# A change to a kernel

A Trainium2 kernel in raw Bass. Each change is traced through the code before it is run; then its result is given, and at the end why.

## The inputs

From the reference program:

~~~python
D_MODEL = 1024
BATCH = 1
SEQ = 256
DEPTH = 1
D_MIX = D_MODEL
ATTN_HEAD_DIM = 64
ATTN_HEADS = (D_MIX // 2) // ATTN_HEAD_DIM
ATTN_WIDTH = ATTN_HEADS * ATTN_HEAD_DIM
DILATED_PATTERNS = ((128, 1), (512, 4), (2048, 16))
ALIBI_MAX_BIAS = 8.0
HGRN_KEY_DIM = 128
HGRN_VAL_DIM = 128
HGRN_HEADS = (D_MIX - ATTN_WIDTH) // HGRN_VAL_DIM
HGRN_WIDTH = HGRN_HEADS * HGRN_VAL_DIM
HGRN_FDIM = HGRN_HEADS * HGRN_KEY_DIM
HGRN_CHUNK = 64
IN_SPLITS = (ATTN_WIDTH, ATTN_WIDTH, ATTN_WIDTH, HGRN_FDIM, HGRN_FDIM, HGRN_FDIM, HGRN_WIDTH, HGRN_WIDTH)
D_IN = 3 * ATTN_WIDTH + 3 * HGRN_FDIM + 2 * HGRN_WIDTH
N_EXPERTS = 16
CAPACITY_FACTOR = 2
D_FF_EXPERT = D_MODEL
NORM_EPS = 1e-6
NEG_INF = -1e30
HEAD_DIM = 64
D_RWKV = D_MODEL // 2
RWKV_HEADS = D_RWKV // HEAD_DIM
DECAY_LORA = 64
ICL_LORA = 64
GATE_LORA = 128
RWKV_GN_EPS = 64e-5
D_MOBA = D_MODEL // 2
MOBA_HEADS = D_MOBA // HEAD_DIM
MOBA_BLOCK = 256
MOBA_TOPK = 3
MOBA_Q_CHUNK = 32
D_SSM = D_MODEL // 2
def setup_inputs(seed=0):
    out = dict(first_inputs(seed))
    for name, value in second_inputs(seed + 1).items():
        if name != "x":
            out[name + "_2"] = value
    return out
def setup_inputs(seed=0):
    import zlib
    import numpy as np
    out = dict(_drawn_inputs(seed))
    spreads = {}
    factors = {'attn_q_norm_w': 5.498,
     'attn_k_norm_w': 5.786,
     'hgrn_lb_fwd': 4.572,
     'hgrn_lb_bwd': 6.532,
     'hgrn_out_norm_w': 3.288,
     'norm2_w': 2.838,
     'rwkv_w2_2': 5.016,
     'rwkv_a0_2': 8.0,
     'rwkv_k_k_2': 37.032,
     'rwkv_k_a_2': 5.346,
     'rwkv_ln_w_2': 34.56,
     'rwkv_ln_b_2': 64.0,
     'ssm_a_re_2': 200.0,
     'ssm_glu_b_2': 58.331,
     'gate_b_2': 4.498,
     'router_group_b_2': 19.154,
     'router_expert_b_2': 17.732,
     'ln2_b_2': 2.735,
     'ssm_a_im_2': 53.736,
     'ssm_b_re_2': 57.872,
     'ssm_b_im_2': 64.0,
     'ssm_c_re_2': 64.0,
     'ssm_c_im_2': 64.0,
     'ssm_log_dt_2': 46.176}
    for name, (base, spread) in spreads.items():
        noise = np.random.default_rng([zlib.crc32(name.encode()), seed]).standard_normal(out[name].shape)
        drawn = base * np.exp(spread * noise) if base else spread * noise
        out[name] = jnp.asarray(drawn.astype(out[name].dtype))
    for name, factor in factors.items():
        out[name] = (out[name] * factor).astype(out[name].dtype)
    return out
~~~

## The kernel

This version passes the check below. Parts that the changes do not touch are left out, as marked.

~~~python
from contextlib import ExitStack
import numpy as np
import concourse.bass as bass
from concourse import mybir
F32 = mybir.dt.float32
ALU = mybir.AluOpType
ACT = mybir.ActivationFunctionType
AXX = mybir.AxisListType.X
P = 128
SEQ = 256
NT = SEQ // P
DM = 1024
KD = DM // P
HEADS, HD = 8, 64
HW = HEADS * HD
GH = 4
E1, CAP, FF1 = 16, 32, 1024
E2, FF2 = 32, 256
NG, EPG = 4, 8
NSLOT = 2 * SEQ
# ... lines 21 to 25 left out
RMS_EPS, LN_EPS, GN_EPS = 1e-6, 1e-5, 64e-5
DEEPNORM_ALPHA = 2 ** 0.25
LOW = 5
def shape_constants():
    parts, at = [], {}
    def put(name, a):
        a = np.asarray(a, np.float32).reshape(P, -1)
        at[name] = (sum(x.shape[1] for x in parts), a.shape[1])
# ... lines 34 to 68 left out
SHARED = {
    "b2_turned": ("n1_turned", 4), "pu_product": ("p1_product", 6), "ssm_b_turned": ("p2_product", 4),
    "ssm_driven": ("da_turned", 4), "pr_product": ("da_scores", 8), "ssm_emitted": ("da_probs_turned", 8),
    "pm_product": ("da_weighed", 8), "pg_product": ("hg_level_used", 16), "rw_lora_out": ("hg_o", 2),
    "rw_cum": ("hg_turned", 2), "rw_turned": ("o1_product", 4), "rw_products": ("n2_turned", 4),
    "rw_W": ("r_logits", 2), "rw_DW": ("r_aff_turned", 1), "rw_WD": ("r_slots_turned", 1),
    "rw_xv": ("r_gathered", 10), "rw_x1": ("r_gated_turned", 4), "b2_T": ("n1_ms", 1),
    "pu_out0": ("n1_rows", 2), "ssm_bT": ("n1_T", 4), "ssm_rotated": ("p1_out0", 6),
    "ssm_scanned": ("da_ms", 1), "ssm_y": ("da_rows", 2), "ssm_gelu_inner": ("p2_out0", 4),
    "ssm_gelu": ("da_T", 4), "pg_out0": ("da_biased", 8), "glu_out": ("da_max", 8),
# ... lines 79 to 92 stand in the diff
    "m2_turned": ("pg_product", 4), "m2_down": ("rw_lora_out", 3), "m2_combined": ("rw_cum", 1),
    "l1_mean": ("b2_T", 4), "l1_var": ("pu_out0", 1), "l1_out": ("ssm_bT", 1), "x2_T": ("ssm_rotated", 8),
    "r2_gmax": ("ssm_scanned", 8), "r2_emax": ("ssm_y", 4), "r2_chosen": ("ssm_gelu_inner", 1),
# ... lines 96 to 107 left out
        self.parts = parts
        self.tensor, self.vector, self.scalar, self.gpsimd, self.sync = tensor, vector, scalar, gpsimd, sync
        self.done, self.held, self.mag, self.v, self.y = done, held, mag, v, y
def in_parts(tensor, vector, scalar, **other):
# ... lines 112 to 116 left out
    return Stage(tensor=whole(tensor), vector=whole(vector), scalar=whole(scalar),
                 parts=(tensor, vector, scalar), **other)
def take_turns(eng, order, **named):
    programs = {letter: program(eng) for letter, program in named.items()}
    for which in order + "".join(letter * 99 for letter in named):
        next(programs[which], None)
# ... lines 123 to 154 left out
def along(ap, extra, where):
    dims = [list(x) for x in ap.ap]
    dims.insert(where, [0, extra])
    return bass.AP(tensor=ap.tensor, offset=ap.offset, ap=dims)
def two_blocks(nc, D, const_at, stop=99):
    ctx = ExitStack()
    sems = {}
    def inc(name):
        while name in SHARED:
            name = SHARED[name][0]
        if name not in sems:
            sems[name] = ctx.enter_context(nc.semaphore(name))
        return sems[name]
    def count(name, n):
        base, first = 0, name
        while name in SHARED:
            base += SHARED[name][1]
            name = SHARED[name][0]
        return inc(first), n + base
    with ctx:
        TOTAL = 52800
        arena = ctx.enter_context(nc.sbuf_tensor("arena", [P, TOTAL], F32))
        psum = ctx.enter_context(nc.psum_tensor("psum", [P, 8, 512], F32))
# ... lines 178 to 186 left out
        vec, a = {}, 0
# ... lines 188 to 200 left out
            return bass.AP(tensor=D["rows"].tensor, offset=a, ap=[[0, P], [1, b - a]])
# ... lines 202 to 208 left out
        def tiny(n):
            small_used[0] += n
            assert small_used[0] <= 1140, small_used
            return small[:, small_used[0] - n:small_used[0]]
        ident = const("ident")
        begin = ctx.enter_context(nc.sbuf_tensor("begin", [1, E2 + 8], mybir.dt.int32))
        x_sb = cols.take("x", NT * DM).rearrange("p (t d) -> p t d", t=NT)
        def bank(b, n=512):
            return psum[:, b, 0:n]
        def banks(b, n):
            return psum[:, b:b + n, :].rearrange("p b n -> p (b n)")
# ... lines 220 to 256 left out
        def slot(u, k, n):
            return ring[slot_number(u)][:, 0:k * n].rearrange("p (k n) -> p k n", k=k)
        def unit_ready(eng, u):
            loads = sum(slot_number(v) == slot_number(u) for v in range(u + 1))
            eng.wait_ge(*count(f"slot_loaded{slot_number(u)}", 16 * loads))
        def load_unit(sp, u, unit):
            src, k, n = unit
            before = [v for v in range(u) if slot_number(v) == slot_number(u)]
            if before:
                sp.wait_ge(*count("units_used", before[-1] + 1))
# ... lines 267 to 278 left out
        def rms_rows(tag, src, ready, out, scratch):
            ss, sd, rs = tiny(2), tiny(2), tiny(2)
            def scalar(act):
# ... lines 282 to 287 left out
                act.activation(sd, rs, ACT.Sqrt).then_inc(inc(tag + "_sd"), 1)
            def vector(dve):
                dve.wait_ge(*count(tag + "_squares", NT))
                dve.tensor_scalar(rs, ss, 1.0 / DM, RMS_EPS, ALU.mult, ALU.add).then_inc(inc(tag + "_ms"), 1)
# ... lines 292 to 333 left out
        def project(tag, lhs, ready, jobs, lanes=2, v_copy=None, a_copy=None, after=(), places=(0, 1, 2, 3)):
# ... lines 335 to 337 left out
            def tensor(pe):
                pe.wait_ge(*count(*ready))
                for sem, n in after:
                    pe.wait_ge(*count(sem, n))
                finished = 0
                for j, (u, kind, sub, n, kt, out) in enumerate(jobs):
                    w = slot(u, kt, n)
                    unit_ready(pe, u)
                    if j >= n_places:
                        pe.wait_ge(*count(f"{tag}_out{(j - n_places) % lanes}", (j - n_places) // lanes + 1))
# ... lines 348 to 350 left out
                    for o, c in blocks:
                        for k in range(kt):
# ... lines 353 to 358 left out
                            if finished:
                                mm.then_inc(inc("units_used"), 1)
# ... lines 361 to 368 left out
                pe.sem_inc(inc("units_used"), 1)
            def copies(eng, lane, copy):
                for j, (u, kind, sub, n, kt, out) in enumerate(jobs):
                    if j % lanes == lane:
# ... lines 373 to 375 left out
                        copy(eng, out, src).then_inc(inc(f"{tag}_out{lane}"), 1)
                        yield
            return in_parts(tensor, lambda dve: copies(dve, 0, v_copy), lambda act: copies(act, 1, a_copy),
                         done=[(f"{tag}_out{n}", (len(jobs) + lanes - 1 - n) // lanes) for n in range(lanes)])
        mixT = cols.take("mixT", KD * SEQ).rearrange("p (k s) -> p k s", k=KD)
# ... lines 381 to 390 left out
        proj1 = project("p1", hT, ("n1_T", KD // 2), jobs, after=[("hg_sigmoids", 6)], places=(3,), **by_scalar)
        jobs = [(6 + u, "tok", t, 512, KD, ig[:, t, 512 * u:512 * u + 512]) for u in range(2) for t in range(NT)]
        proj2 = project("p2", hT, ("n1_T", KD // 2), jobs, after=[*proj1.done, ("hg_low", 1)], places=(3, 2), **by_scalar)
        def attention(tag, src, inputs_done, out, mask, norm, banks_free=(), qkT=None, out_banks=(7, 7), second_free=()):
# ... lines 395 to 402 left out
            if norm:
                sq = cols.take(tag + "sq", NT * 2 * HW)
                ms, sd = tiny(32), tiny(32)
            def prepare(dve):
# ... lines 407 to 409 left out
                dve.tensor_scalar(ms, ms, 1.0 / HD, RMS_EPS, ALU.mult, ALU.add).then_inc(inc(tag + "_ms"), 1)
# ... lines 411 to 430 left out
            def products(pe):
# ... lines 432 to 434 left out
                for sem, n in (*inputs_done, *banks_free):
                    pe.wait_ge(*count(sem, n))
# ... lines 437 to 453 left out
                def turn(h):
# ... lines 455 to 459 left out
                            mm = pe.transpose(bank(6)[:, k * SEQ + t * P:k * SEQ + (t + 1) * P],
                                              sc[h % 2][:, t, k * P:(k + 1) * P], ident)
                    mm.then_inc(inc(tag + "_probs_turned"), 1)
                def weigh(h):
                    pe.wait_ge(*count(tag + "_probsT", h + 1))
                    if h % 2 == 0 and h >= 4:
                        pe.wait_ge(*count(tag + "_out", h // 2 - 1))
                    if h == 2:
                        for sem, n in second_free:
                            pe.wait_ge(*count(sem, n))
                    o = weighed(h // 2)[64 * (h % 2):64 * (h % 2) + 64]
# ... lines 471 to 484 left out
            def softmax(dve):
# ... lines 486 to 498 left out
                def divide(h):
                    dve.wait_ge(*count(tag + "_exp", h + 1))
                    step(dve.reciprocal(rden[:, 2 * h:2 * h + 2], den[:, 2 * h:2 * h + 2]))
                    dve.tensor_tensor(sc[h % 2], sc[h % 2], along(rden[:, 2 * h:2 * h + 2], SEQ, 2), ALU.mult)\
                       .then_inc(inc(tag + "_probs"), 1)
                def take_out(pair):
                    dve.wait_ge(*count(tag + "_weighed", 2 * pair + 2))
                    dve.tensor_copy(out[:, pair], weighed(pair))\
                       .then_inc(inc(tag + "_out"), 1)
# ... lines 508 to 520 stand in the diff
                    act.activation(sd, ms, ACT.Sqrt).then_inc(inc(tag + "_sd"), 1)
                else:
                    for j in range(4):
# ... lines 524 to 552 left out
        attention1 = attention("da", qkv, proj1.done, mixT[:, 0:4], const("dilated").rearrange("p (t s) -> p t s", t=NT), True,
                               banks_free=[("hg_score_copied", GH)])
        def hgrn():
# ... lines 556 to 562 left out
            low = take("low", LOW * 256)
            near = take("near", 256)
            o_sb = take("o", 1024).rearrange("p (t c) -> p t c", t=NT)
# ... lines 566 to 571 left out
            ms, sd = tiny(8), tiny(8)
# ... lines 573 to 575 left out
            eye, siblings = const("eye32"), const("sibling").rearrange("p (l t) -> p l t", l=LOW)
            g_in = ig[:, :, HW:2 * HW]
# ... lines 578 to 589 left out
            def project_gates(pe):
                pe.wait_ge(*count("n1_T", KD // 2))
                for j in range(6):
# ... lines 593 to 595 left out
                    for e in range(2):
                        c = (2 * (j % 2) + e) * P
                        for k in range(KD):
                            mm = pe.matmul(raw(j)[:, e * SEQ:(e + 1) * SEQ], slot(j // 2, KD, 512)[:, k, c:c + P], hT[:, k],
                                           start=(k == 0), stop=(k == KD - 1))
                            if j in (2, 4) and e == 0 and k == 0:
                                mm.then_inc(inc("units_used"), 1)
                    mm.then_inc(inc("hg_projected"), 1)
                pe.wait_ge(*count("hg_projected", 6))
                pe.sem_inc(inc("units_used"), 1)
# ... lines 606 to 617 left out
            def pairs(act):
# ... lines 619 to 624 left out
                act.wait_ge(*count("hg_level_used", 16))
# ... lines 626 to 628 left out
            def outputs(act):
                act.wait_ge(*count("hg_o", NT))
                act.activation(o_sb, banks(0, 2).rearrange("p (t c) -> p t c", t=NT), ACT.Copy).then_inc(inc("hg_o_copied"), 1)
                yield
                act.wait_ge(*count("hg_ms", 1))
                act.activation(sd, ms, ACT.Sqrt).then_inc(inc("hg_sd"), 1)
                yield
                for sem, n in proj2.done:
                    act.wait_ge(*count(sem, n))
                act.wait_ge(*count("hg_near", 1))
                act.activation(sig.rearrange("p (t c) -> p t c", t=NT), g_in, ACT.Sigmoid).then_inc(inc("hg_gate"), 1)
# ... lines 640 to 677 left out
            def levels(dve):
                step = vchain(dve)
                dve.wait_ge(*count("const_loaded", 32))
                for l in range(7):
                    n = 1 << l
                    for half, number in halves(l):
# ... lines 684 to 689 left out
                        dve.wait_ge(*count("hg_level_used", number))
                        for arr, lower, upper in ((q2, t_b[:, :, 1], t_f[:, :, 0]), (k2, t_f[:, :, 1], t_b[:, :, 0])):
                            for u, other in ((0, lower), (1, upper)):
                                v = arr[:, u, 512 * half:512 * half + 512].rearrange("p (j u i) -> p j u i", u=2, i=n)[:, :, u]
# ... lines 694 to 707 stand in the diff
                dve.wait_ge(*count("hg_score_copied", GH))
                nearv = near.rearrange("p (h s t) -> p h s t", h=GH, s=NT)
                at = [(slice(32 * b, 32 * b + 32), s, s * P + 32 * b) for b in range(4) for s in range(NT)]
                for r, s, c in at:
                    last = dve.tensor_tensor(score[r, :, s, c:c + 32], score[r, :, s, c:c + 32], along(eye[r], GH, 1), ALU.mult)
                step(last)
                for r, s, c in at:
                    last = dve.tensor_tensor(score[r, :, s, c:c + 32], score[r, :, s, c:c + 32], nearv[r, :, s], ALU.add)
                last.then_inc(inc("hg_score"), 1)
            def rows(dve):
                step = vchain(dve)
                dve.wait_ge(*count("hg_o_copied", 1))
# ... lines 720 to 742 stand in the diff
                    for half, number in halves(l):
                        pe.wait_ge(*count("hg_level", number))
                        if l < LOW:
                            pe.wait_ge(*count("hg_k_pairs", number))
                        for h in (2 * half, 2 * half + 1):
                            if l < LOW:
# ... lines 749 to 765 left out
                        mm.then_inc(inc("hg_level_used"), 1)
                        yield
            def products(pe):
# ... lines 769 to 778 left out
                for sem, n in proj2.done:
                    pe.wait_ge(*count(sem, n))
                for j in range(2):
                    for c in (2 * j, 2 * j + 1):
                        for t in range(NT):
# ... lines 784 to 790 stand in the diff
        cols.release("hT", "qkv", "ig", "daqkT", "dasc0", "dasc1", "dapT0", "dapT1", "dasq",
                     "hg_low", "hg_near", "hg_o", "hg_score")
        cols.release("mixT")
        h2 = cols.take("h2", NT * DM, top=True).rearrange("p (t d) -> p t d", t=NT)
        chosen = cols.take("chosen", NT * E1 * CAP, top=True)
# ... lines 796 to 799 left out
        gated_T2 = cols.take("gated_T2", 4 * SEQ).rearrange("p (g s) -> p g s", g=4)
        xin = cols.take("xin", E1 * KD * CAP).rearrange("p (e k c) -> p e k c", e=E1, k=KD)
        FIRST = 4
# ... lines 803 to 826 stand in the diff
                        pe.wait_ge(*count("n2_T", 1))
                    for j in range(4):
# ... lines 829 to 831 left out
                def route(t, ks):
                    pe.wait_ge(*count("n2_T", 2 * t + ks[-1] // 4 + 1))
                    for k in ks:
# ... lines 835 to 858 stand in the diff
                    mm = pe.transpose(bank(1)[0:E1, t * P:(t + 1) * P], aff[:, t], ident)
                mm.then_inc(inc("r_aff_turned"), 1)
                pe.wait_ge(*count("r_slots", 1))
                for t in range(NT):
                    mm = pe.transpose(bank(6)[:, t * E1:(t + 1) * E1], place[0:E1, t * P:(t + 1) * P], ident[0:E1, 0:E1])
                mm.then_inc(inc("r_slots_turned"), 1)
                pe.wait_ge(*count("n2_rows", NT))
# ... lines 866 to 876 left out
            def gather_other(pe, k):
# ... lines 878 to 882 left out
            def take_other(dve, k):
                dve.wait_ge(*count("r_gathered", 2 + k + 1))
                dve.tensor_scalar(xin[:, FIRST:E1, k], bank(6 + k % 2)[:, 0:others].rearrange("p (e c) -> p e c", c=CAP),
                                  vec["norm2_w_by_four"][:, k:k + 1], None, ALU.mult).then_inc(inc("r_xin"), 1)
            def turn_gated(pe, n):
# ... lines 888 to 896 left out
            def copy_gated(act, n):
# ... lines 898 to 900 left out
            def scalar(act):
                def square(n, t, c):
# ... lines 903 to 935 stand in the diff
                    dve.tensor_tensor(part, part, bank(2 * t + c), ALU.add).then_inc(inc("o1_out0"), 1)
                def copy_turned(t, half):
# ... lines 938 to 966 stand in the diff
                dve.tensor_tensor(aff, aff, along(total, E1, 2), ALU.mult).then_inc(inc("r_aff"), 1)
                dve.wait_ge(*count("r_aff_turned", 1))
                w = work[0:E1]
                step(dve.tensor_copy(w, bank(1)[0:E1, 0:SEQ]))
                for _ in range(CAP // 8):
                    step(dve.max(best[0:E1], w))
                    step(dve.match_replace(w, best[0:E1], w, -1.0))
                step(dve.tensor_scalar(picked[0:E1], w, -0.5, None, ALU.is_lt))
                step(dve.tensor_tensor_scan(place[0:E1], ones_row[0:E1], picked[0:E1], 0.0, ALU.mult, ALU.add))
                dve.tensor_tensor(place[0:E1], place[0:E1], picked[0:E1], ALU.mult).then_inc(inc("r_slots"), 1)
# ... lines 977 to 990 left out
            def gate(dve):
                dve.wait_ge(*count("r_gathered", 2 + KD))
                dve.tensor_tensor(gated.rearrange("p (a c) -> p a c", c=CAP), chosen.rearrange("p (a c) -> p a c", c=CAP),
                                  along(aff.rearrange("p t e -> p (t e)"), CAP, 2), ALU.mult).then_inc(inc("r_gated"), 1)
            def gpsimd(pool):
# ... lines 996 to 999 left out
                for h in range(2):
                    for e in range(2):
                        c = slice(CAP * e, CAP * e + CAP)
                        last = pool.tensor_tensor(o[:, :, 1 - h, c], i[:, :, h, c], along(w[:, :, h, e], CAP, 2), ALU.mult)
# ... lines 1004 to 1010 stand in the diff
            hid_T = cols.take("e1_hid_T", 256)
# ... lines 1012 to 1018 stand in the diff
            def sync(sp):
                for e in range(E1):
                    for j, (name, half) in enumerate(weights):
# ... lines 1022 to 1024 left out
                        if slot_number(u) == 6 and u == U_E1 + 6:
                            sp.wait_ge(*count("hg_out", 2))
                            sp.wait_ge(*count("o1_out0", 4))
# ... lines 1028 to 1030 left out
                        if before:
                            sp.wait_ge(*count("units_used", before[-1] + 1))
# ... lines 1033 to 1035 left out
            def tensor(pe):
# ... lines 1037 to 1045 left out
                for e in range(E1):
                    u = U_E1 + 6 * e
                    for which, (ps, sem) in enumerate(((gate_ps, "e1_gate"), (up_ps, "e1_up"))):
                        for half in range(2):
# ... lines 1050 to 1053 left out
                            for j in range(4):
                                k = 4 * half + j
                                for n in range(2):
                                    mm = pe.matmul(ps[32 * n:32 * n + 32], xin[:, e, k], w[:, j, 512 * n:512 * n + 512],
                                                   start=(k == 0), stop=(k == KD - 1))
                                    if k == 0 and n == 0 and (which or e % 4):
                                        mm.then_inc(inc("units_used"), 1)
                                    if k == 3 and n == 1:
                                        mm.then_inc(inc("units_used"), 1)
                        mm.then_inc(inc(sem), 1)
# ... lines 1064 to 1071 left out
                    for c in range(4):
                        mm = pe.matmul(turned_ps[:, 64 * c:64 * c + 64], by_four[:, c], ident[0:64, 0:64],
                                       start=True, stop=True)
                        if c == 0:
                            mm.then_inc(inc("units_used"), 1)
                    mm.then_inc(inc("e1_turned"), 1)
                    pe.wait_ge(*count("e1_hid_T", e + 1))
                    for half in range(2):
                        unit_ready(pe, u + 4 + half)
                        w = slot(u + 4 + half, 4, DM)
                        for j in range(4):
                            for n in range(2):
                                at = 32 * ((e + 2 * n) % 4)
# ... lines 1085 to 1087 left out
                        mm.then_inc(inc("units_used" if half == 0 else "e1_down"), 1)
                    if e == 3:
                        turn_gated(pe, 3)
                    if e % 4 == 3:
                        pe.wait_ge(*count("e1_down", e + 1))
                        pe.sem_inc(inc("units_used"), 1)
# ... lines 1094 to 1130 left out
        def ssm_setup():
# ... lines 1132 to 1139 left out
            def scalar(act):
                act.wait_ge(*count("first_loaded", 32))
                act.activation(v["dt"], vec["log_dt"], ACT.Exp).then_inc(inc("ssm_dt"), 1)
# ... lines 1143 to 1266 left out
        def ssm():
# ... lines 1268 to 1276 left out
            def tensor(pe):
# ... lines 1278 to 1285 left out
                def drive(s):
                    if s >= 2:
                        pe.wait_ge(*count("ssm_rotated", s - 1))
                    for r in range(2):
                        for i in range(2):
                            tile = 2 * s + i
                            rows = slice(32 * (tile % 4), 32 * (tile % 4) + 32)
# ... lines 1293 to 1413 left out
        def rwkv():
# ... lines 1415 to 1418 left out
            gg, aa, kk = tok("g"), tok("a"), tok("kk")
# ... lines 1420 to 1431 left out
            ms, sd, bonus, pc = tiny(16), tiny(16), tiny(16), tiny(16)
# ... lines 1433 to 1720 left out
                        dve.tensor_copy(flat(xv), banks(2, 2)).then_inc(inc("rw_xv_out"), 1)
# ... lines 1722 to 1798 left out
                pe.sem_inc(inc("units_used"), 1)
# ... lines 1800 to 1824 left out
        def layer_norm(tag, ready, w, b):
            mean, ss, sd = tiny(NT), tiny(NT), tiny(NT)
            squares = cols.take(tag + "_squares", DM)
# ... lines 1828 to 1841 left out
                dve.tensor_tensor(x_sb, x_sb, along(ln_rows[b], NT, 1), ALU.add).then_inc(inc(tag + "_out"), 1)
# ... lines 1843 to 1859 left out
        def out_and_norm():
# ... lines 1861 to 1863 left out
            parts = [tiny(12) for t in range(NT)]
            mean_var = [tiny(2) for t in range(NT)]
            ms, sd, rs, shift, unread = tiny(NT), tiny(NT), tiny(NT), tiny(NT), tiny(1)
            raw = [bank(4, 36), bank(0, 36)]
            turned = [bank(5), bank(6), bank(7), bank(5)]
            def tensor(pe):
                def project_out(t, c, ks):
                    u = U_OUT2 + c
                    if t == 0:
                        unit_ready(pe, u)
                    for k in ks:
                        mm = pe.matmul(bank(2 * t + c), mergedT[:, k, t * P:(t + 1) * P], slot(u, KD, 512)[:, k],
                                       start=(k == 0), stop=(k == KD - 1))
                        if (t, c, k) == (1, 1, 0):
                            mm.then_inc(inc("units_used"), 1)
                    if ks[-1] == KD - 1:
                        mm.then_inc(inc("o2_product"), 1)
# ... lines 1881 to 1888 left out
                def route(t, ks):
                    pe.wait_ge(*count("x2_T", 2 * t + ks[-1] // 4 + 1))
                    for k in ks:
                        mm = pe.matmul(raw[t], x3T[:, k, t * P:(t + 1) * P], w_wide[:, k, 0], start=(k == 0), stop=(k == KD - 1))
                    if ks[-1] == KD - 1:
                        mm.then_inc(inc("r2_logits"), 1)
# ... lines 1895 to 1913 left out
                pe.sem_inc(inc("units_used"), 1)
# ... lines 1915 to 1926 left out
            def vector(dve):
# ... lines 1928 to 1932 left out
                def add_out(t, c):
                    dve.wait_ge(*count("o2_product", 2 * t + c + 1))
                    part = x_sb[:, t, 512 * c:512 * (c + 1)]
                    dve.scalar_tensor_tensor(part, part, DEEPNORM_ALPHA, bank(2 * t + c), ALU.mult, ALU.add)\
                       .then_inc(inc("o2_out0"), 1)
                    dve.wait_ge(*count("o2_out0", 2 * t + c + 1))
                    step(dve.bn_stats(parts[t][:, 6 * c:6 * c + 6], part))
# ... lines 1940 to 1950 left out
                def rows(t):
                    normal_rows(dve, t)
# ... lines 1953 to 1977 left out
        def route2():
            em = cols.take("r2_em", NT * E2).rearrange("p (t e) -> p t e", t=NT)
            er = cols.take("r2_er", NT * E2).rearrange("p (t e) -> p t e", t=NT)
            er_T, rank, ones_row = cols.take("r2_er_T", SEQ), cols.take("r2_rank", SEQ), cols.take("r2_ones", SEQ)
# ... lines 1982 to 2109 left out
        class Finish:
# ... lines 2111 to 2126 left out
            def rows(self, dve):
                step = vchain(dve)
                dve.wait_ge(*count("ln_rows_loaded", 80))
                for t in range(NT):
                    dve.wait_ge(*count("l2_sd", t + 1))
                    step(dve.reciprocal(self.rs[:, t:t + 1], self.sd[:, t:t + 1]))
                    for n in range(2):
                        c = slice(512 * n, 512 * n + 512)
                        dve.scalar_tensor_tensor(x_sb[:, t, c], bank(2 * t + n), self.mean_var[t][:, 0:1], ln_rows["ln2_w"][:, c],
                                                 ALU.subtract, ALU.mult).then_inc(inc("l2_scaled"), 1)
                        dve.wait_ge(*count("l2_scaled", 2 * t + n + 1))
                        dve.scalar_tensor_tensor(x_sb[:, t, c], x_sb[:, t, c], self.rs[:, t:t + 1], ln_rows["ln2_b"][:, c],
                                                 ALU.mult, ALU.add).then_inc(inc("l2_out"), 1)
        finish = Finish()
        def experts2():
# ... lines 2142 to 2176 left out
            def sync(sp):
# ... lines 2178 to 2180 left out
                sp.wait_ge(*count("units_used", U_END))
# ... lines 2182 to 2246 left out
            def scalar(act):
# ... lines 2248 to 2250 left out
                def loop(subs):
                    R = 2 * subs
                    def take_tokens(g, u):
                        pair, sub, q = place_of(g, u, subs)
                        for h in range(2):
                            at = act.value_load(begin[:, bass.ds(pair * 2 + h, 1)], min_val=0, max_val=NSLOT)
# ... lines 2257 to 2327 left out
        def _(sp):
# ... lines 2329 to 2333 left out
        @block.tensor
        def _(pe):
            turn1.tensor(pe)
# ... lines 2337 to 2344 stand in the diff
            proj_u.tensor(pe)
            beside_rwkv = one_after_other(proj_qkv2.parts[0], proj_gates_tail.parts[0])(pe)
            take_turns(pe, "baaba" + "ab" * 11 + "bcb" + "cc" + "bb" + "cc", a=proj_rkv.parts[0], b=ssm_scan.parts[0],
                       c=lambda pe: (next(beside_rwkv) for _ in range(5)))
            glu_proj.tensor(pe)
            take_turns(pe, "gr" + "ggr" + "g" * 7 + "r" + "ggr" + "gr" * 6 + "r" + "gr" + "grrgr" * 3 + "gggggg" + "t" + "mm" + "t" + "r" + "tm" * 14,
                       g=lambda pe: beside_rwkv, r=rwkv7.parts[0], t=attention2.parts[0], m=merged.parts[0])
# ... lines 2352 to 2355 left out
        def _(dve):
            norm1.vector(dve)
            turn1.vector(dve)
            ssm_par.vector(dve)
            bounds, gates, levels, spots, hgrn_rows = hgrn2.parts[1]
# ... lines 2361 to 2370 stand in the diff
            turn3.vector(dve)
            proj_u.vector(dve)
# ... lines 2373 to 2376 left out
            take_turns(dve, "mt" + "tm" * 7 + "t", m=merged.parts[1], t=attention2.parts[1])
# ... lines 2378 to 2380 left out
        def _(act):
            norm1.scalar(act)
            ssm_par.scalar(act)
            bounds_exp, sigmoids, pairs, hgrn_outputs = hgrn2.parts[2]
# ... lines 2385 to 2393 stand in the diff
            act.wait_ge(*count("ssm_tables", 1))
            proj_u.scalar(act)
            proj_rkv.vector(act)
            copies_beside = proj_qkv2.parts[1](act)
            next(copies_beside)
# ... lines 2399 to 2412 left out
        def _(pool):
# ... lines 2414 to 2418 left out
def kernel(**inputs):
# ... lines 2420 to 2441 left out
    rows = {
# ... lines 2443 to 2474 left out
~~~

## The check

Each version is built for the chip and then run in the instruction-level simulator with its race detector on. The run must end, and the outputs must be finite and agree with the reference within bounds. A version can fail by a data race, a semaphore race, a deadlock, NaN or inf, wrong values, a read of memory that it has not written, or a refusal by the build. The simulator fills memory that was never written with NaN and refuses most reads of bytes that still belong to an earlier tile.

## Change 1, to the kernel above

~~~diff
--- before.py
+++ after.py
@@ -79,14 +79,14 @@
     "rw_lora": ("da_probs", 8), "rw_pre": ("da_out", 4), "rw_decay": ("hg_lb_less_max", 1),
     "rw_bonus": ("hg_level", 16), "rw_cum_before": ("hg_score", 1),
     "rw_scaled": ("hg_ms", 1), "rw_T": ("hg_rows", 1), "rw_products_out": ("hg_out", 2),
-    "rw_inv": ("o1_out0", 4), "rw_xv_out": ("n2_ms", 2), "rw_state": ("n2_rows", 2), "rw_x": ("n2_T", 4),
+    "rw_inv": ("o1_out0", 4), "rw_xv_out": ("n2_ms", 1), "rw_state": ("n2_rows", 2), "rw_x": ("n2_T", 4),
     "rw_y": ("r_max", 2), "rw_gn_ms": ("r_aff", 1), "rw_y_rows": ("r_slots", 1), "rw_out": ("r_chosen", 2),
     "mb_rows": ("r_gated", 1), "pt_out0": ("r_xin", 10), "pu_out1": ("n1_squares", 2),
     "pr_out0": ("n1_sd", 1), "pm_out0": ("da_sd", 1),
     "glu_sigmoid": ("da_exp", 8), "rw_lora_act": ("da_probsT", 8),
     "rw_gate": ("hg_lb_exp", 1), "rw_post": ("hg_sigmoids", 6), "rw_sd": ("hg_k_pairs", 10),
     "rw_exp": ("hg_score_copied", 4), "rw_W_out": ("hg_o_copied", 1), "rw_u_out": ("hg_gate", 1),
-    "rw_y2_out": ("hg_sd", 1), "rw_gn_sd": ("n2_squares", 3), "pn_out0": ("n2_sd", 2),
+    "rw_y2_out": ("hg_sd", 1), "rw_gn_sd": ("n2_squares", 4), "pn_out0": ("n2_sd", 1),
     "pt_out1": ("r_exp", 1), "mb_exp": ("r_gated_T", 4), "x2_turned": ("b2_turned", 4),
     "r2_logits": ("pu_product", 2), "r2_er_turned": ("ssm_b_turned", 2), "r2_before": ("ssm_driven", 8),
     "r2_turned_back": ("pr_product", 7), "r2_gathered": ("ssm_emitted", 8), "m2_in": ("pm_product", 10),
@@ -508,13 +508,14 @@
                 bias(0)
                 for h in range(HEADS):
                     divide(h)
+                    if norm and h % 2 == 0 and h:
+                        take_out(h // 2 - 1)
                     if h + 1 < HEADS:
                         bias(h + 1)
-                    if norm and h % 2 or not norm and h % 2 == 0 and h:
-                        take_out((h - 1) // 2)
+                    if not norm and h % 2 == 0 and h:
+                        take_out(h // 2 - 1)
                     yield
-                if not norm:
-                    take_out(HEADS // 2 - 1)
+                take_out(HEADS // 2 - 1)
             def exps(act):
                 if norm:
                     act.wait_ge(*count(tag + "_ms", 1))
@@ -694,14 +695,14 @@
                                 last = dve.tensor_tensor(v, v, along(other, n, 2), ALU.mult)
                         last.then_inc(inc("hg_level"), 1)
                     yield
-                    if l == LOW:
-                        dve.wait_ge(*count("hg_level_used", 2 * LOW))
-                        lowv = low.rearrange("p (l e t) -> p l e t", l=LOW, e=8)
-                        step(dve.tensor_tensor(lowv, banks(0, 3)[:, 0:LOW * 256].rearrange("p (l e t) -> p l e t", l=LOW, e=8),
-                                               along(siblings, 8, 2), ALU.mult))
-                        dve.sem_inc(inc("hg_low"), 1)
-                        dve.tensor_reduce(near, low.rearrange("p (l e) -> p e l", l=LOW), AXX, ALU.add).then_inc(inc("hg_near"), 1)
-                        yield
+                dve.wait_ge(*count("hg_level_used", 2 * LOW))
+                lowv = low.rearrange("p (l e t) -> p l e t", l=LOW, e=8)
+                step(dve.tensor_tensor(lowv, banks(0, 3)[:, 0:LOW * 256].rearrange("p (l e t) -> p l e t", l=LOW, e=8),
+                                       along(siblings, 8, 2), ALU.mult))
+                dve.sem_inc(inc("hg_low"), 1)
+                yield
+                dve.tensor_reduce(near, low.rearrange("p (l e) -> p e l", l=LOW), AXX, ALU.add).then_inc(inc("hg_near"), 1)
+                yield
             def spots(dve):
                 step = vchain(dve)
                 dve.wait_ge(*count("hg_near", 1))
@@ -720,23 +721,28 @@
                 o_heads = o_sb.rearrange("p t (h v) -> p (t h) v", v=P)
                 sq = score.rearrange("p h s t -> p (h s t)")[:, 0:1024]
                 step(dve.tensor_tensor(sq.rearrange("p (t c) -> p t c", t=NT), o_sb, o_sb, ALU.mult))
+                yield
                 step(dve.tensor_reduce(ms, sq.rearrange("p (h v) -> p h v", v=P), AXX, ALU.add))
                 dve.tensor_scalar(ms, ms, 1.0 / P, RMS_EPS, ALU.mult, ALU.add).then_inc(inc("hg_ms"), 1)
                 yield
                 dve.wait_ge(*count("hg_sd", 1))
                 step(dve.reciprocal(sd, sd))
                 step(dve.tensor_tensor(o_heads, o_heads, along(sd, P, 2), ALU.mult))
+                yield
                 step(dve.tensor_tensor(o_heads, o_heads, along(row["out_norm_w"], 8, 1), ALU.mult))
                 yield
+                for sem, n in proj2.done:
+                    dve.wait_ge(*count(sem, n))
+                step(dve.tensor_tensor(o_sb, o_sb, g_in, ALU.mult))
+                yield
                 dve.wait_ge(*count("hg_gate", 1))
-                step(dve.tensor_tensor(o_sb, o_sb, g_in, ALU.mult))
                 dve.tensor_tensor(o_sb, o_sb, sig.rearrange("p (t c) -> p t c", t=NT), ALU.mult).then_inc(inc("hg_rows"), 1)
                 yield
                 for j in range(2):
                     dve.wait_ge(*count("hg_turned", j + 1))
                     dve.tensor_copy(mixT[:, 4 + 2 * j:6 + 2 * j], bank(2 + j).rearrange("p (e s) -> p e s", e=2))\
                        .then_inc(inc("hg_out"), 1)
-                yield
+                    yield
             def level_products(pe):
                 for l in range(8):
                     n = 1 << l
@@ -784,7 +790,7 @@
                             mm = pe.transpose(bank(2 + j)[:, (c % 2) * SEQ + t * P:(c % 2) * SEQ + (t + 1) * P],
                                               o_sb[:, t, c * P:(c + 1) * P], ident)
                     mm.then_inc(inc("hg_turned"), 1)
-                yield
+                    yield
             return Stage(tensor=project_gates, parts=((level_products, products), (bounds, gates, levels, spots, rows),
                                                       (bounds_exp, sigmoids, pairs, outputs)))
         hgrn2 = hgrn()
@@ -803,24 +809,43 @@
         def out_and_route():
             work, picked, place, ones_row = (cols.take("r_" + n, SEQ, top=True) for n in ("work", "picked", "count", "ones"))
             aff = tiny(NT * E1).rearrange("p (t e) -> p t e", t=NT)
-            squares, ms, sd, rs = tiny(3), tiny(NT), tiny(NT), tiny(NT)
+            squares, ms, sd, rs = tiny(4), tiny(NT), tiny(NT), tiny(NT)
             nmax, total, best, slot_of = tiny(NT), tiny(NT), tiny(8), tiny(NT * E1)
             wr = w_router.rearrange("p (k e) -> p k e", k=KD)
             logits = [bank(4, E1), bank(0, E1)]
             turned = [bank(5), bank(6), bank(7), bank(5)]
             by_tile = chosen.rearrange("p (t c) -> p t c", t=NT)
             first, others = FIRST * CAP, (E1 - FIRST) * CAP
+            def project_out(pe, t, c, ks):
+                for k in ks:
+                    mm = pe.matmul(bank(2 * t + c), mixT[:, k, t * P:(t + 1) * P], slot(8 + c, KD, 512)[:, k],
+                                   start=(k == 0), stop=(k == 3))
+                if ks[-1] == 3:
+                    mm.then_inc(inc("o1_product"), 1)
+            def project_first(pe):
+                pe.wait_ge(*count("hg_o_copied", 1))
+                pe.wait_ge(*count("da_out", 1))
+                for c in range(2):
+                    unit_ready(pe, 8 + c)
+                for c in range(2):
+                    project_out(pe, 0, c, (0,))
+                yield
+                pe.wait_ge(*count("hg_out", 2))
+                for t in range(NT):
+                    for c in range(2):
+                        project_out(pe, t, c, (0, *range(4, KD)) if t else range(4, KD))
+                        yield
+                pe.wait_ge(*count("da_out", 2))
+                for t in range(NT):
+                    for c in range(2):
+                        project_out(pe, t, c, (1,))
+                yield
+                pe.wait_ge(*count("da_out", 3))
+                for t in range(NT):
+                    for c in range(2):
+                        project_out(pe, t, c, (2,))
+                yield
             def tensor(pe):
-                def project_out(t, c, ks):
-                    if t == 0:
-                        unit_ready(pe, 8 + c)
-                    for k in ks:
-                        mm = pe.matmul(bank(2 * t + c), mixT[:, k, t * P:(t + 1) * P], slot(8 + c, KD, 512)[:, k],
-                                       start=(k == 0), stop=(k == KD - 1))
-                        if (t, c, k) == (1, 1, 0):
-                            mm.then_inc(inc("units_used"), 1)
-                    if ks[-1] == KD - 1:
-                        mm.then_inc(inc("o1_product"), 1)
                 def turn(t, half):
                     pe.wait_ge(*count("o1_out0", 2 * t + half + 1))
                     if (t, half) == (1, 1):
@@ -835,24 +860,20 @@
                         mm = pe.matmul(logits[t], x2_T[:, k, t * P:(t + 1) * P], wr[:, k], start=(k == 0), stop=(k == KD - 1))
                     if ks[-1] == KD - 1:
                         mm.then_inc(inc("r_logits"), 1)
-                pe.wait_ge(*count("hg_out", 2))
                 pe.wait_ge(*count("da_out", HEADS // 2))
                 pe.wait_ge(*count("r_weighted", 1))
-                project_out(0, 0, range(KD))
-                project_out(0, 1, range(KD))
-                project_out(1, 0, range(4))
+                for t in range(NT):
+                    for c in range(2):
+                        project_out(pe, t, c, (3,))
                 turn(0, 0)
                 turn(0, 1)
-                project_out(1, 0, range(4, KD))
-                route(0, range(KD))
-                project_out(1, 1, range(6))
+                pe.wait_ge(*count("o1_product", 4))
+                pe.sem_inc(inc("units_used"), 2)
                 turn(1, 0)
-                project_out(1, 1, range(6, KD))
-                route(1, range(2))
-                pe.wait_ge(*count("o1_product", 4))
-                pe.sem_inc(inc("units_used"), 1)
+                route(0, range(4))
                 turn(1, 1)
-                route(1, range(2, 4))
+                route(0, range(4, KD))
+                route(1, range(4))
                 route(1, range(4, KD))
                 pe.wait_ge(*count("r_aff", 1))
                 for t in range(NT):
@@ -903,33 +924,26 @@
                     act.activation(h2[:, t, c], x_sb[:, t, c], ACT.Square, scale=DM ** -0.5, accum_out=squares[:, n:n + 1])\
                        .then_inc(inc("n2_squares"), 1)
                     act.wait_ge(*count("n2_squares", n + 1))
-                def root(t):
-                    act.wait_ge(*count("n2_ms", t + 1))
-                    act.activation(sd[:, t:t + 1], ms[:, t:t + 1], ACT.Sqrt).then_inc(inc("n2_sd"), 1)
                 def rows(t):
-                    act.wait_ge(*count("n2_rs", t + 1))
                     act.activation(h2[:, t], x_sb[:, t], ACT.Copy, scale=rs[:, t:t + 1]).then_inc(inc("n2_rows"), 1)
-                act.wait_ge(*count("o1_out0", 2))
-                square(0, 0, slice(0, DM))
-                root(0)
-                rows(0)
-                act.wait_ge(*count("o1_out0", 3))
-                square(1, 1, slice(0, 512))
-                act.wait_ge(*count("o1_out0", 4))
-                square(2, 1, slice(512, DM))
-                root(1)
-                act.wait_ge(*count("n2_rs", 2))
+                for n in range(4):
+                    act.wait_ge(*count("o1_out0", n + 1))
+                    square(n, n // 2, slice(512 * (n % 2), 512 * (n % 2) + 512))
+                act.wait_ge(*count("n2_ms", 1))
+                act.activation(sd, ms, ACT.Sqrt).then_inc(inc("n2_sd"), 1)
+                act.wait_ge(*count("n2_rs", 1))
                 for t in range(NT):
                     act.wait_ge(*count("r_max", t + 1))
                     ins = act.activation(aff[:, t], logits[t], ACT.Exp, scale=rs[:, t:t + 1], bias=nmax[:, t:t + 1],
                                          accum_out=total[:, t:t + 1])
                 ins.then_inc(inc("r_exp"), 1)
+                rows(0)
                 rows(1)
+            def weights_first(dve):
+                dve.wait_ge(*count("router_loaded", 16))
+                dve.tensor_tensor(wr, wr, along(vec["norm2_w"], E1, 2), ALU.mult).then_inc(inc("r_weighted"), 1)
             def vector(dve):
                 step = vchain(dve)
-                dve.wait_ge(*count("router_loaded", 16))
-                dve.tensor_tensor(wr, wr, along(vec["norm2_w"], E1, 2), ALU.mult).then_inc(inc("r_weighted"), 1)
-                dve.memset(ones_row, 1.0)
                 def add_out(t, c):
                     dve.wait_ge(*count("o1_product", 2 * t + c + 1))
                     part = x_sb[:, t, 512 * c:512 * (c + 1)]
@@ -938,29 +952,26 @@
                     dve.wait_ge(*count("n2_turned", 2 * t + half + 1))
                     dve.tensor_copy(x2_T[:, 4 * half:4 * half + 4, t * P:(t + 1) * P],
                                     turned[2 * t + half].rearrange("p (k s) -> p k s", k=4)).then_inc(inc("n2_T"), 1)
-                def inverse_root(t):
-                    dve.wait_ge(*count("n2_sd", t + 1))
-                    dve.reciprocal(rs[:, t:t + 1], sd[:, t:t + 1]).then_inc(inc("n2_rs"), 1)
                 def highest(t):
                     dve.wait_ge(*count("r_logits", t + 1))
-                    dve.wait_ge(*count("n2_rs", t + 1))
+                    dve.wait_ge(*count("n2_rs", 1))
                     step(dve.tensor_reduce(nmax[:, t:t + 1], logits[t], AXX, ALU.max, negate=True))
                     dve.tensor_tensor(nmax[:, t:t + 1], nmax[:, t:t + 1], rs[:, t:t + 1], ALU.mult).then_inc(inc("r_max"), 1)
-                add_out(0, 0)
-                add_out(0, 1)
-                dve.wait_ge(*count("n2_squares", 1))
-                dve.tensor_scalar(ms[:, 0:1], squares[:, 0:1], RMS_EPS, None, ALU.add).then_inc(inc("n2_ms"), 1)
+                for t in range(NT):
+                    for c in range(2):
+                        add_out(t, c)
                 copy_turned(0, 0)
                 copy_turned(0, 1)
-                inverse_root(0)
-                add_out(1, 0)
+                dve.wait_ge(*count("n2_squares", 4))
+                by_half = squares.rearrange("p (t c) -> p t c", c=2)
+                step(dve.tensor_tensor(ms, by_half[:, :, 0], by_half[:, :, 1], ALU.add))
+                dve.tensor_scalar(ms, ms, RMS_EPS, None, ALU.add).then_inc(inc("n2_ms"), 1)
+                copy_turned(1, 0)
+                copy_turned(1, 1)
+                dve.wait_ge(*count("n2_sd", 1))
+                dve.reciprocal(rs, sd).then_inc(inc("n2_rs"), 1)
+                dve.memset(ones_row, 1.0)
                 highest(0)
-                copy_turned(1, 0)
-                add_out(1, 1)
-                dve.wait_ge(*count("n2_squares", 3))
-                dve.tensor_scalar(ms[:, 1:2], squares[:, 1:2], squares[:, 2:3], RMS_EPS, ALU.add, ALU.add).then_inc(inc("n2_ms"), 1)
-                copy_turned(1, 1)
-                inverse_root(1)
                 highest(1)
                 dve.wait_ge(*count("r_exp", 1))
                 step(dve.reciprocal(total, total))
@@ -1004,7 +1015,7 @@
                 last.then_inc(inc("r_gated_crossed"), 1)
             cols.release("r_work", "r_picked", "r_count", "r_ones")
             return Stage(tensor=tensor, vector=vector, scalar=scalar, gpsimd=gpsimd,
-                         parts=(gather_other, take_other, turn_gated, copy_gated, gate))
+                         parts=(gather_other, take_other, turn_gated, copy_gated, gate, project_first, weights_first))
         routing = out_and_route()
         def experts1():
             hid = cols.take("e1_hid", 512)
@@ -1012,7 +1023,7 @@
             y_sb = cols.take("e1_y", DM)
             hid_T4 = hid_T.rearrange("p (c n m) -> p c n m", c=4, n=2)
             gate_ps, up_ps, turned_ps, y_ps = bank(0)[0:64], bank(1)[0:64], bank(2), banks(3, 2)
-            gather_other, take_other, turn_gated, copy_gated, gate_all = routing.parts
+            gather_other, take_other, turn_gated, copy_gated, gate_all = routing.parts[0:5]
             weights = [("w_expert_gate", 0), ("w_expert_gate", 1), ("w_expert_up", 0), ("w_expert_up", 1),
                        ("w_expert_down", 0), ("w_expert_down", 1)]
             beside = {0: range(0, 3), 1: range(3, 6), 2: range(6, KD)}
@@ -2337,8 +2348,8 @@
             hgrn2.tensor(pe)
             level_products, hgrn_products = hgrn2.parts[0]
             take_turns(pe, "pppp" + "llp" * 8, p=proj1.parts[0], l=level_products)
-            take_turns(pe, "aat" + "at" + "at" + "ht" + "tht" + "tat" + "taat" + "tat" + "tt" + "tt" + "tht",
-                       a=proj2.parts[0], t=attention1.parts[0], h=hgrn_products)
+            take_turns(pe, "aaaa" + "hh" + "t" + "a" + "t" + "a" + "tat" + "tat" + "txt" + "thht" + "txt" + "txtx" + "txt" + "txtx",
+                       a=proj2.parts[0], t=attention1.parts[0], h=hgrn_products, x=routing.parts[5])
             routing.tensor(pe)
             moe1.tensor(pe)
             turn3.tensor(pe)
@@ -2361,10 +2372,11 @@
             bounds(dve)
             gates(dve)
             heads1 = attention1.parts[1](dve)
-            take_turns(dve, "lllll" + "t" + "ll" + "t" + "l", l=levels, t=lambda dve: (next(heads1) for _ in range(2)))
+            take_turns(dve, "lllllll" + "l" + "t" + "l" + "t", l=levels, t=lambda dve: (next(heads1) for _ in range(2)))
             spots(dve)
+            routing.parts[6](dve)
             next(heads1)
-            take_turns(dve, "ttt" + "h" + "t" + "h" + "ttt" + "h" + "t", t=lambda dve: heads1, h=hgrn_rows)
+            take_turns(dve, "thh" * 4 + "tttt", t=lambda dve: heads1, h=hgrn_rows)
             routing.vector(dve)
             moe1.vector(dve)
             dve.wait_ge(*count("ssm_tables", 1))
@@ -2385,9 +2397,9 @@
             bounds_exp(act)
             sigmoids(act)
             exps1 = attention1.parts[2](act)
-            take_turns(act, "k" + "cc" + "k" + "c" + "kk" + "c" + "k" + "t" + "cc" + "k", k=pairs, c=proj1.parts[1],
+            take_turns(act, "k" + "cc" + "k" + "c" + "kk" + "c" + "k" + "c" + "k" + "t" + "c", k=pairs, c=proj1.parts[1],
                        t=lambda act: (next(exps1) for _ in range(1)))
-            take_turns(act, "c" + "t" + "c" + "tt" + "h" + "tt" + "c" + "h" + "t" + "c" + "h" + "ttt", c=proj2.parts[1],
+            take_turns(act, "cch" + "tc" + "th" + "tch" + "ttttt", c=proj2.parts[1],
                        t=lambda act: exps1, h=hgrn_outputs)
             routing.scalar(act)
             moe1.scalar(act)
~~~

### Trace

1. The hunks in the diff's order.
   - SHARED: `n2_ms` base 2 to 1, `n2_squares` 3 to 4, `n2_sd` 2 to 1.
   - `softmax`: `take_out` moves for the `norm` case (bank 7, `mixT[:, 0:4]`, `da_out`).
   - `levels`: the low block moves after level 6, with a yield before `near` (banks 0 to 2).
   - `rows`: more yields; the `g_in` product moves before the gate wait.
   - `products`: a yield per `hg_turned`.
   - `out_and_route`: `project_out` is split over k with `project_first`; `units_used` rises by 2 once; statistics are merged over both row tiles; `weights_first` is separate.
   - `routing.parts[0:5]`, and new turn strings on PE, DVE and ACT.

2. SHARED totals. `n2_squares` is raised by `square(n)` for n = 0..3, so 4. `n2_ms` is raised by one `tensor_scalar`, so 1. `n2_sd` is raised by one Sqrt over `[P, 2]`, so 1. All three new bases agree. `n2_rs` falls from 2 to 1; its waits are now `("n2_rs", 1)`. No printed SHARED entry chains on it, and lines 96 to 107 are left out. `o1_out0` stays 4, `n2_T` 4 and `n2_rows` 2.

3. `softmax`. The new `take_out(0)` comes after `divide(2)` and waits `da_weighed` 2. The old one came at h = 1, after `bias(2)`, with the same wait. Could the later position starve PE? PE needs `da_out` 1 only at `weigh(4)`, which needs `probsT` 5 and so `divide(4)`. h = 2, 4, 6 take pairs 0, 1, 2 and the tail takes pair 3: four in all. `weigh(6)` needs `da_out` 2, given at h = 4. For `not norm`, (h-1)//2 equals h//2-1 at even h. No new cycle.

4. `levels`. After seven yields the eighth step waits `hg_level_used` 10, multiplies under `step`, and increments `hg_low`. The ninth reduces into `near`. `low` is complete before the reduce because `step` waits. PE proj2 waits `hg_low` before banks 3 and 2, and the `hg_o` products follow `hg_score`, which follows `hg_near`. Banks 0 to 2 therefore keep their low scores until the read.

5. The first ACT string is k cc k c kk c k c k t c: six k, six c. The sixth k waits `hg_level_used` 16. Could PE be waiting for a copy behind it? PE runs pppp then llp eight times, twelve p steps for six jobs in bank 3, apparently two per job. Job 5 would start at p11 and need `p1_out0` 5, the fifth c, which precedes the sixth k. DVE has raised the last `hg_level` before its first t. Then t waits `da_ms`. The sixth c follows t, as before, when two copies did, so `prepare` did not need them first.

6. The second set of strings. PE: aaaa hh t a t a tat tat txt thht txt txtx txt txtx. That gives 8 a and 18 t, both as before, 4 h and 7 x. `project_first` has 1 + 4 + 1 + 1 = 7 yields. hh now precedes every t: it needs `hg_score` from `spots`, which follows two chunks of `heads1`. Printed lines make chunk 1 lead to `da_ms`; chunk 2 appears to be the normalising after `da_sd`. Lines 411 to 430, which would show a wait on PE there, are left out. The single `next(heads1)` after `spots` fits the copy of turned q and k, so nothing printed shows a cycle.

7. Head by head, taking two PE steps as a prefix and two per head. ACT runs c c h t c t h t c h ttttt. DVE runs t r1 r2, t r3 r4, t r5 r6, t r7 r8, tttt.
   - First trip: r1 needs `hg_o_copied`, from ACT's first h, fed by PE's hh. r3 needs `hg_sd`, behind the third copy; PE's sixth a follows its second t.
   - Middle: r5 waits proj2, whose last a follows the fifth t, needing only `divide(1)`. r6 needs `hg_gate`, ACT's third h after the fourth c. x1, after the seventh t, needs `da_out` 1, made at DVE head 2 from `da_weighed` 2 (sixth t). PE's later hh needs `hg_rows` 1, already made by r6, and r7 needs `hg_turned`, issued after the ninth t.
   - Last: x2 needs `hg_out` 2 (r8). x6 needs `da_out` 2 and x7 needs 3, from DVE heads 4 and 6. All are earlier.

8. PSUM accumulation. The Trainium skill's PSUM page says a start clears the bits of its own bank and written quadrants only. Banks 0 and 1 start at k = 0 after `hg_o_copied`; banks 2 and 3 start in x4 and x5 after `hg_out` 2. k orders are 0, 4..7, 1, 2, 3, each once, with the increment at k = 3. Does another group start in those banks in between? The `hg_turned` transposes write banks 2 and 3 only, before x4; attention's printed banks are 6 and 7. proj2 has drained by `proj2.done`. The sums survive.

9. Data read by those matmuls. `mixT[:, 0]` has `da_out` 1, k = 1 has 2, k = 2 has 3, k = 3 has `HEADS // 2`, and k = 4..7 have `hg_out` 2. Slots 8 and 9 have `unit_ready`. `units_used` gains 2 after `o1_product` 4, the old total, and no slot is freed early.

10. `rows`. (o·g)·sig replaces the same product in effect; `g_in` is guarded by the proj2 waits and each dependent product by `step`. `sig` still waits `hg_near`.

11. Routing. DVE: four `add_out`, copies (0,0) and (0,1), `n2_squares` 4, copies (1,0) and (1,1), `n2_sd`. PE: `turn(1, 1)` reuses bank 5 after `n2_T` 1; `route(0)` writes bank 4; `route(1)` writes bank 0 after `o1_out0` 4. Route waits are 1, 2, 3, 4. ACT waits `n2_rs` 1 before Exp, and both `rows` follow it. Could `h2` scratch hit `mixT` still being read? The old code wrote `h2[:, 0]` while PE read every k of `mixT` for t = 1, and `h2[:, 1, 0:512]` with (1, 1) pending. A contiguous overlap large enough to matter in the new order would meet those reads too.

12. `weights_first` waits `router_loaded` 16 on DVE before the heads. The router load's place on its queue is left out. `ones_row` is set before several stepped DVE instructions and the scan. `squares` adds one column per partition to `tiny`; the total against 1140 cannot be formed.

13. Forecast: no printed line yields a fault. The riskiest new access is the early accumulation in banks 0 to 3, closed by `hg_o_copied` and `hg_out` 2. The remaining doubt is a deadlock through PE's early hh, or through the router load, in unprinted lines.

Verdict before the run: it passes the check (chance of passing: 80 in 100).

### Result

The version failed with a data race.

~~~text
PsumBankConflict: PSUM bank conflict (core 0): PE WRITE(psum) and the earlier DVE READ(psum) both use PSUM bank 7, partitions 0-31, and nothing orders them: the earlier instruction is DVE instruction #244 and engine PE is only synchronized with DVE instructions through #243.
Prior Instruction I-5447 : DVE TensorCopy wait:S[da_weighed]>=4 out=[dt.float32@arena_set+32058:[[52800, 128], [1, 256]]] in=[dt.float32@psum_set+3840:[[4096, 128], [1, 256]]]  update:S[da_out]++1
Current Instruction I-1093 :  PE Matmult wait:S[da_out]>=1 out=[dt.float32@psum_set+3584:[[4096, 64], [1, 256]]] in=[dt.float32@arena_set+44090:[[52800, 128], [1, 256]], dt.float32@arena_set+37178:[[52800, 128], [1, 64]]] start_tensor_calc=True stop_tensor_calc=False tile_size=(128, 64) tile_position=(0, 0) 
~~~

## Trying a fix

The earlier instruction is `take_out(1)`: DVE reads bank 7 from column 256 (3840 - 3584), waits `da_weighed` 4 and raises `da_out` to 2. The current one is the first matmul of `weigh(4)`, writing bank 7 from column 0 after `da_out` 1 only. Other columns of one bank and quadrant still collide. Formerly `take_out(1)` stood before `divide(4)`, so the `probsT` 5 wait covered it. The moved `take_out` under `if norm and h % 2 == 0 and h` now follows that divide. `weigh(6)` has the same gap with `take_out(2)`; `weigh(2)` is likely covered only by `project_first`'s wait. For `norm`, each even `weigh(h)` from 2 must wait `da_out` h // 2. Adding that in `weigh` keeps the new DVE order.

~~~diff
--- before.py
+++ after.py
@@ -463,6 +463,6 @@
                 def weigh(h):
                     pe.wait_ge(*count(tag + "_probsT", h + 1))
-                    if h % 2 == 0 and h >= 4:
-                        pe.wait_ge(*count(tag + "_out", h // 2 - 1))
+                    if h % 2 == 0 and h >= (2 if norm else 4):
+                        pe.wait_ge(*count(tag + "_out", h // 2 if norm else h // 2 - 1))
                     if h == 2:
                         for sem, n in second_free:
~~~

Waits of `da_out` 1, 2 and 3 before `weigh(2)`, `weigh(4)` and `weigh(6)` put each read of bank 7 before the next pair's write. Each count comes from a `take_out` directly after `divide(h)`, on which `weigh(h)` already depends, and it needs only `weigh(h - 1)`, so no cycle arises. No count or space total changes, and the second attention keeps its waits. What remains is a later fault in the new routing or accumulation order that this race hid. Chance of passing: 77 in 100.

The patched version passed the check.

The pass confirms that the missing `da_out` order was the fault; the patched version was not run on a chip. The patch cures it: each even `weigh(h)` from 2 now waits for the previous pair's read of bank 7. The overlap of that read with the next product, which it removes, is the fault itself. No run tested the wait at h = 2 alone, and `project_first` likely supplies that order already; the lines that place `weigh(2)` among the attention's turns are left out. Another printed place to mend is `softmax`, where `take_out` could go back before `divide(h)`, but that would take back this part of the change.

## Why change 1 failed

The rule that decides the case is in the Trainium skill's page on PSUM: accesses of two engines are kept apart by bank and quadrant, not by address. The page reports `PSUM_COLLISION` and wrong reads even at disjoint columns, so a chip would be harmed whenever the two accesses overlap. Before the change, the place of `take_out` in DVE's order protected these lines; the explicit `da_out` wait covered only the reuse of the same half.

The trace in hindsight. Step 3 went wrong. It saw the move and asked only "Could the later position starve PE?", closing with "No new cycle." It recorded that "PE needs `da_out` 1 only at `weigh(4)`", but never asked which accesses the old position of `take_out` had ordered. The word "only" there is also false: `project_first` waits for `da_out` 1 in x1, after the seventh t, as step 7 itself records.

The signature prints `out_banks=(7, 7)` and the call for `attention1` passes no other value, so every pair shares bank 7. That was enough to test the count in `weigh` against the pair read just before.

Step 8 settled banks 0 to 3 and dismissed attention with "attention's printed banks are 6 and 7", without testing bank 7 against itself. Its finding on banks 0 to 3 stands, as the patched version passes.

Step 13 carried the miss into the forecast: "no printed line yields a fault" was false, since the wait in `weigh`, the new place of `take_out` and `out_banks=(7, 7)` are all printed.

To carry over. When a PSUM evacuation moves past the increment that lets the next matmul start, check by bank and quadrant, not by columns, whether what that matmul waits for still comes after the read. A wait for the same half's reuse does not cover the other half.
